# Transformer layer: two gated FFNs, state-space and attention mixing, final norm

A Trainium2 kernel in Tile, and a series of changes to it. Each change is traced through the code, then its result is given.

The kernel runs a gated FFN, a mixing stage with a state-space branch and windowed attention, a second gated FFN and a final norm, with the residual kept in eight tiles `self.x`. Most weights come by `nc.sync` DMA into `wraw`, ScalarE and VectorE, in a few places GpSimd, split them into high and low parts, and `mm3` makes three matmuls of the parts into a PSUM tile. In the second FFN the first four hidden tiles are plain products; the other 18 go two at a time through `pair`, which makes seven products on quarter blocks held in `self.xq`, filled by the steps that `quarters` returns. The pools give three slots per tag in `wp`, 43 slots of `m2`, eight PSUM tiles `ps`, and two slots each for the tags "big" and "u4". The code shown sets no semaphore by hand: Tile derives the waits from the order in which the code reads and writes each tile.

## The inputs

The reference program's inputs, by name, type and shape:

~~~text
x: float32 [1, 512, 1024]
ffn1_norm: float32 [1, 1024]
ffn1_w_gate: float32 [1, 1024, 2816]
ffn1_w_up: float32 [1, 1024, 2816]
ffn1_w_down: float32 [1, 2816, 1024]
mix_norm: float32 [1, 1024]
w_in: float32 [1, 1024, 1280]
ssm_A_re: float32 [1, 32, 64]
ssm_A_im: float32 [1, 32, 64]
ssm_log_dt: float32 [1, 32]
ssm_B_re: float32 [1, 32, 64, 16]
ssm_B_im: float32 [1, 32, 64, 16]
ssm_C_re: float32 [1, 32, 16, 64]
ssm_C_im: float32 [1, 32, 16, 64]
ssm_D: float32 [1, 512]
ssm_w_glu: float32 [1, 512, 512]
ssm_b_glu: float32 [1, 512]
attn_sinks: float32 [1, 8]
ssm_out_norm: float32 [1, 512]
attn_out_norm: float32 [1, 512]
w_out: float32 [1, 1024, 1024]
ffn2_norm: float32 [1, 1024]
ffn2_w_gate: float32 [1, 1024, 2816]
ffn2_w_up: float32 [1, 1024, 2816]
ffn2_w_down: float32 [1, 2816, 1024]
final_norm: float32 [1024]
~~~

## The kernel

This version passes the check below. Parts that the changes do not touch are left out, as marked.

~~~python
from contextlib import ExitStack
import numpy as np
import concourse.bacc as bacc
import concourse.bass as bass
import concourse.tile as tile
from concourse import mybir
from concourse.bass_utils import run_bass_kernel_spmd
F32 = mybir.dt.float32
F32R = mybir.dt.float32r
I32 = mybir.dt.int32
AF = mybir.ActivationFunctionType
ALU = mybir.AluOpType
AX = mybir.AxisListType
P = 128
D = 1024
L = 512
KT = D // P
DFF = 2816
NF = DFF // P
NG = 32
NP = NG // 2
SC = 16
T = 8
NCH = L // T
NH = 8
HD = 64
HALF = 8
EPS = 1e-6
FGROUPS = {1: ((0, 6), (6, 12), (12, 17), (17, 22)), 2: ((0, 4), (4, 10), (10, 14), (14, 18), (18, 22))}
HEADS = [0, 1, 4, 5, 2, 3, 6, 7]
TAIL_EARLY = 0
PR_AT = (0, 0, 1)
PRB_AT = (0, 1, 3)
NCL = 4
SCALED = -1.0 / 8192.0
RND = 12582912.0
ORDER = ("R0 K0 U1 K1 U0 R1 u0 U2 U3 u1 k0 l0 C0 u2 u3 P0 l1 t0 C1 P1 C2 L0 C3 q0 q3 Y0 q2 q1 Q2 Y1 Z0 Q0 Q1 "
         "S4 S0 Q3 E4 S5 S1 S2 E0 E1 S3 E2 T0 Z1 E5 E3 S6 E6 T1 G0 G1 T2 T5 G2 V0 G3 N0 T3 S7 E7 T4 V1 T6 O0 "
         "D0 V2 T7 D1 D2 D3 V3 W0 M0 O1 W1 O2 W2 M1 O3 W3 X0 W4 N1 w2 W5 w0 X1 X2 X3 X4 W6 x0 w1 x1 w4 w3 w5 "
         "X5 X6 x2 w6 W7 x3 X7 x4 w7 x5 x6 x7")
ENGINES = ("higlu1=G hiout00=G loglu1=G loout00=G lowq3=G pt01=V pt11=V pt20=A pt21=V pt30=A pt31=V pt41=V "
         "pt51=V ql1=G ql3=G ro00=G ro02=G ro10=G ro11=V rope83=G s0000=G s0001=G s0010=G s0100=G s0101=G "
         "s1011=G s1111=G y001=A y011=A yh000=V yh100=V yh101=V yh111=V yl000=G yl010=G yl110=G zi0=V zr0=V "
         "zr1=V")
PIO2 = [float.fromhex("0x1.92p+0"), float.fromhex("0x1.fb4p-12"), float.fromhex("0x1.4442d18469899p-24")]
def lay_out(inp):
    g = {n: np.asarray(a, dtype=a.dtype) for n, a in inp.items()}
    c = np.ascontiguousarray
    out = {}
    out["xT"] = c(g["x"].reshape(L, D).T.reshape(KT, P, L))
    def wtiles(w):
        k, m = w.shape
        return w.reshape(k // P, P, m // P, P).transpose(2, 1, 0, 3)
    for i in (1, 2):
        gt = wtiles(g[f"ffn{i}_w_gate"][0])
        up = wtiles(g[f"ffn{i}_w_up"][0])
        out[f"wgu{i}"] = c(np.stack([gt, up], axis=1))
        out[f"wd{i}"] = c(wtiles(g[f"ffn{i}_w_down"][0]))
    gu = out.pop("wgu2")
    out["wgu2"] = c(gu[:NCL])
    pr = gu[NCL:].reshape((NF - NCL) // 2, 2, 2, P, 2, 4 * P)
    out["wgs2"] = c(pr.transpose(0, 2, 1, 3, 4, 5).reshape((NF - NCL) // 2, 2, 2, P, 8 * P))
    f0 = FGROUPS[2][-1][0]
    out["wdt"] = c(g["ffn2_w_down"][0, f0 * P:].reshape(NF - f0, P, D))
    out["wd2"] = c(out["wd2"][:, :, :f0])
    out["gfin"] = c(np.tile(g["final_norm"][None, :], (P, 1)))
    w_in = g["w_in"][0]
# ... lines 68 to 74 left out
    def cols(v):
        return v.reshape(-1, P).T
    out["gains"] = c(np.concatenate(
        [cols(g["ffn1_norm"][0]), cols(g["mix_norm"][0]), cols(g["ffn2_norm"][0]), cols(g["final_norm"]),
         cols(g["ssm_out_norm"][0]), cols(g["attn_out_norm"][0]), cols(g["ssm_b_glu"][0]),
         np.tile(g["attn_sinks"][0][HEADS][None, :], (P, 1))], axis=1))
    def dup(a):
        return np.tile(a.T, (2, 1))
    out["sprm"] = c(np.concatenate(
        [dup(g["ssm_A_re"][0]), dup(g["ssm_A_im"][0]), np.tile(g["ssm_log_dt"][0][None, :], (P, 1))], axis=1))
    def pairs(a):
        return a.reshape(NP, 2 * 64, SC).transpose(1, 0, 2).reshape(P, NP * SC)
    out["sB"] = c(np.concatenate([pairs(g["ssm_B_re"][0]), pairs(g["ssm_B_im"][0])], axis=1))
    cre = g["ssm_C_re"][0].transpose(2, 0, 1)
    cim = g["ssm_C_im"][0].transpose(2, 0, 1)
# ... lines 90 to 101 left out
    inv = np.float32(500000.0) ** (-np.arange(HALF, dtype=np.float32) * np.float32(2.0) / np.float32(16.0))
    ang = np.arange(L, dtype=np.float32)[:, None] * inv.astype(np.float32)[None, :]
    cs, sn = np.cos(ang.astype(np.float64)), np.sin(ang.astype(np.float64))
    tab = np.concatenate([cs, cs, -sn, sn], axis=1).astype(np.float32)
    tab = tab.reshape(4, P, 32).transpose(1, 0, 2).reshape(P, 128)
    q = np.arange(P)[:, None]
    s = np.arange(2 * P)[None, :]
    diff = q + P - s
    mask = np.where((diff >= 0) & (diff < P), 0.0, -1e30)
    sgn = np.where(np.arange(P) < 64, 1.0, -1.0)[:, None]
    out["cst"] = c(np.concatenate([np.eye(P), np.ones((P, P)), tab, mask, sgn], axis=1).astype(np.float32))
    return out
class Body:
    def __init__(self, ctx, tc, d, out):
        self.tc, self.nc, self.d, self.out = tc, tc.nc, d, out
        self.small = []
        self.chain = {}
        self.engines = dict(kv.split("=") for kv in ENGINES.split())
        self.cp = ctx.enter_context(tc.tile_pool(name="cp", bufs=1))
        self.wp = ctx.enter_context(tc.tile_pool(name="wp", bufs=3))
        self.tp = ctx.enter_context(tc.tile_pool(name="tp", bufs=2))
        self.m2p = ctx.enter_context(tc.tile_pool(name="m2p", bufs=43))
        self.pp = ctx.enter_context(tc.tile_pool(name="pp", bufs=8, space=bass.MemoryType.PSUM))
        self.dp = ctx.enter_context(tc.tile_pool(name="dp", bufs=1, space=bass.MemoryType.DRAM))
    def eng(self, key, default="V"):
        nc = self.nc
        return {"V": nc.vector, "G": nc.gpsimd, "A": nc.scalar}[self.engines.get(key, default)]
    def copy(self, key, out, x, default="A"):
        e = self.eng(key, default)
        (e.copy if e is self.nc.scalar else e.tensor_copy)(out, x)
    def m2(self, dt=F32, name="m2"):
        return self.m2p.tile([P, 512], dt, name=name, tag="m2")
    def ps(self, name="ps"):
        return self.pp.tile([P, 512], F32, name=name, tag="ps")
    def tiny(self, n, name, dt=F32):
        return self.tp.tile([P, n], dt, name=name)
    def weight_tiles(self):
        return (self.wp.tile([P, 1024], F32, name="wraw"), self.wp.tile([P, 1024], F32R, name="whi"),
                self.wp.tile([P, 1024], F32R, name="wlo"))
    def weight_part(self, tiles, src, c0, c1, key=""):
        raw, hi, lo = (t[:, c0:c1] for t in tiles)
        self.nc.sync.dma_start(raw, src[:, c0:c1])
        self.copy("hi" + key, hi, raw)
        self.eng("lo" + key).tensor_tensor(lo, raw, hi.bitcast(F32), op=ALU.subtract)
    def weight(self, src, cols, key=""):
        t = self.weight_tiles()
        self.weight_part(t, src, 0, cols, key)
        return t[1][:, :cols], t[2][:, :cols]
    def mm3(self, out, wh, wl, xh, xl, start, stop, **kw):
        mm = self.nc.tensor.matmul
        mm(out, wh, xh, start=start, stop=False, **kw)
        mm(out, wh, xl, start=False, stop=False, **kw)
        mm(out, wl, xh, start=False, stop=stop, **kw)
        if self.small:
            self.small.pop(0)()
    def drain(self):
        while self.small:
            self.small.pop(0)()
    def split_gain(self, x, g):
        nc = self.nc
        hi = self.m2(F32R, "hi")
        nc.scalar.activation(hi, x, AF.Copy, scale=g)
        lo = self.m2(F32R, "lo")
        nc.vector.scalar_tensor_tensor(lo, x, g, hi.bitcast(F32), op0=ALU.mult, op1=ALU.subtract)
        return hi, lo
    def split(self, x):
        nc = self.nc
        hi = self.m2(F32R, "hi")
        nc.scalar.copy(hi, x)
        lo = self.m2(F32R, "lo")
        nc.vector.tensor_tensor(lo, x, hi.bitcast(F32), op=ALU.subtract)
        return hi, lo
    def rsqrt(self, v, n):
        nc = self.nc
        y = self.tiny(n, "rs_y")
        nc.vector.tensor_scalar(y.bitcast(I32), v.bitcast(I32), -0.5, 1597463007.0, op0=ALU.mult, op1=ALU.add)
        for i in range(3):
# ... lines 179 to 182 left out
            z = self.tiny(n, "rs_y") if i < 2 else self.tp.tile([P, n], F32, name="rs_o", bufs=4)
# ... lines 184 to 189 left out
        def mm(tt, i):
            nc.tensor.matmul(pr[:, tt:tt + 1], pieces[i][:, tt * P:(tt + 1) * P], self.ones[:, 0:1],
                             start=(i == 0), stop=(i == len(pieces) - 1))
        def last():
            v = self.tiny(4, "rs_v")
            nc.vector.tensor_scalar(v, pr[:, 0:4], 1.0 / dim, EPS, op0=ALU.mult, op1=ALU.add)
            done(self.rsqrt(v, 4))
# ... lines 197 to 217 left out
        def __init__(self, b):
            self.b, self.acc, self.n = b, None, 0
            self.pieces = []
        def add(self, x, last=False):
            b = self.b
            sq = b.m2(name="sq")
            b.nc.scalar.activation(sq, x, AF.Square)
            if self.acc is None:
                self.acc = sq
            else:
                b.nc.gpsimd.tensor_tensor(self.acc, self.acc, sq, op=ALU.add)
            if last:
                self.pieces = [self.acc]
    def consts(self):
        nc = self.nc
        self.cst = self.cp.tile([P, 641], F32, name="cst")
        self.gains = self.cp.tile([P, 52], F32, name="gains")
# ... lines 235 to 244 left out
    def start(self):
        nc = self.nc
        self.prenorm(self.g_ffn1)
        self.x = [self.cp.tile([P, 512], F32, name=f"x{k}") for k in range(KT)]
# ... lines 249 to 258 left out
    def first_norm(self):
        self.nc.sync.dma_start(self.cst, self.d["cst"])
        self.ones_r = self.cp.tile([P, P], F32R, name="ones_r")
        self.nc.vector.tensor_copy(self.ones_r, self.ones)
        for k in range(KT):
            self.ss.add(self.x[k], last=(k == KT - 1))
        self.norm_tok()
    def warm_up(self):
        nc = self.nc
        z = self.m2(mybir.dt.bfloat16, "zero")
        nc.vector.memset(z, 0.0)
        nc.scalar.activation(self.tiny(1, "warm"), z[:, 0:1], AF.Silu)
        ps = self.ps("warm")
        for _ in range(8):
            nc.tensor.matmul(ps, z[:, 0:P], z, start=True, stop=True)
    def prenorm(self, g):
        self.xg = []
        self.ss = self.SumSq(self)
        self.next_gain = g
    def prenorm_tile(self, m):
        g = self.next_gain
        if g is not None:
            self.xg.append(self.split_gain(self.x[m], g[:, m:m + 1]))
        self.ss.add(self.x[m], last=(m == KT - 1))
    def norm_tok(self):
        self.rstd_tok(self.ss.pieces, D, lambda r: setattr(self, "rtok", r))
    def norm_bcast(self):
        self.drain()
        self.R = self.rstd_bcast(self.rtok)
    def activate(self, pg, pu):
        nc = self.nc
        g = self.m2(name="g")
        nc.vector.tensor_tensor(g, pg, self.R, op=ALU.mult)
        s = self.m2(name="s")
        nc.scalar.activation(s, g, AF.Silu)
        u = self.m2(name="u")
        nc.vector.tensor_tensor(u, pu, self.R, op=ALU.mult)
        a = self.m2(name="a")
        nc.vector.tensor_tensor(a, s, u, op=ALU.mult)
        return self.split(a)
    def first_pair(self, i, wgu, xg):
        if i == 1:
            ws = self.first
            cuts = [(k, k + 1) for k in range(KT)]
        else:
            ws = [self.weight(wgu[0, gu].rearrange("p k m -> p (k m)"), 1024) for gu in range(2)]
            cuts = [(0, KT - 1), (KT - 1, KT)]
        pair = [self.ps("gu") for _ in range(2)]
        for k0, k1 in cuts:
            if i == 2 and k1 == KT:
                self.norm_tok()
            for (wh, wl), ps in zip(ws, pair):
                for k in range(k0, k1):
                    self.mm3(ps, wh[:, k * P:(k + 1) * P], wl[:, k * P:(k + 1) * P], xg[k][0], xg[k][1],
                             k == 0, k == KT - 1)
        return pair
    def ffn(self, i, next_gain, extra):
        nc = self.nc
        xg = self.xg
        wgu, wd = self.d[f"wgu{i}"], self.d[f"wd{i}"]
        def background():
            if extra:
                extra.pop(0)()
        groups = FGROUPS[i]
        hooks = {(1, 1): self.first_norm, (2, 1): self.norm_bcast}
        ready = max(hooks)[0]
        for gi, (f0, f1) in enumerate(groups):
            acts = []
            pend = []
            for f in range(f0, f1):
                if f == 0:
                    pend.append(self.first_pair(i, wgu, xg))
                    continue
                pair = []
                for gu in range(2):
                    wh, wl = self.weight(wgu[f, gu].rearrange("p k m -> p (k m)"), 1024)
                    ps = self.ps("gu")
                    for k in range(KT):
                        self.mm3(ps, wh[:, k * P:(k + 1) * P], wl[:, k * P:(k + 1) * P], xg[k][0], xg[k][1],
                                 k == 0, k == KT - 1)
                    pair.append(ps)
                    hook = hooks.get((f, gu))
                    if hook:
                        hook()
                    else:
                        background()
                pend.append(pair)
                while pend and f >= ready:
                    acts.append(self.activate(*pend.pop(0)))
            last = gi == len(groups) - 1
            if last:
                self.prenorm(next_gain)
            nf = f1 - f0
            for m in range(KT):
                wh, wl = self.weight(wd[m, :, f0:f1].rearrange("p k m -> p (k m)"), nf * P)
                ps = self.ps("dn")
                for j in range(nf):
                    self.mm3(ps, wh[:, j * P:(j + 1) * P], wl[:, j * P:(j + 1) * P], acts[j][0], acts[j][1],
                             j == 0, j == nf - 1)
                nc.vector.scalar_tensor_tensor(self.x[m], ps, 0.5, self.x[m], op0=ALU.mult, op1=ALU.add)
                if last:
# ... lines 360 to 362 left out
        while extra:
            extra.pop(0)()
    def down(self, wd, f0, f1, acts, after):
        nf = f1 - f0
        for m in range(KT):
            wh, wl = self.weight(wd[m, :, f0:f1].rearrange("p k m -> p (k m)"), nf * P)
            ps = self.ps("dn")
            for j in range(nf):
                self.mm3(ps, wh[:, j * P:(j + 1) * P], wl[:, j * P:(j + 1) * P], acts[j][0], acts[j][1],
                         j == 0, j == nf - 1)
            self.nc.vector.scalar_tensor_tensor(self.x[m], ps, 0.5, self.x[m], op0=ALU.mult, op1=ALU.add)
            after()
    def quarters(self):
        nc, cp = self.nc, self.cp
        V, A, G = nc.vector, nc.scalar, nc.gpsimd
        h = []
        def scaled():
            for k in range(KT):
                t = self.m2(name="h")
                V.scalar_tensor_tensor(t, self.x[k], self.g_ffn2[:, k:k + 1], self.R, op0=ALU.mult, op1=ALU.mult)
                h.append((t[:, 0:256], t[:, 256:512]))
        big = [cp.tile([P, 4, 1024], F32R, name="xq", tag="big", bufs=2) for _ in range(2)]
        homes = [b[:, i] for b in big for i in range(4)]
        homes += [cp.tile([P, 1024], F32R, name="xr", tag="rce", bufs=3) for _ in range(3)]
        homes += [cp.tile([P, 1024], F32R, name="xu", tag="u4", bufs=2) for _ in range(2)]
        homes += [cp.tile([P, 1024], F32R, name="xx")]
        names = ("b11", "b21", "b22", "t1", "n2", "t3", "t4")
        self.xq = {n: [t.rearrange("p (k c) -> p k c", k=4) for t in homes[2 * i:2 * i + 2]]
                   for i, n in enumerate(names)}
        def split(n, ks, x, sign):
            hi, lo = (t[:, ks] for t in self.xq[n])
            if sign > 0:
                A.copy(hi, x)
                V.tensor_tensor(lo, x, hi.bitcast(F32), op=ALU.subtract)
            else:
                A.mul(hi, x, -1.0)
                V.scalar_tensor_tensor(lo, x, -1.0, hi.bitcast(F32), op0=ALU.mult, op1=ALU.subtract)
        def sums(ks):
            e, d, t2, t4 = (self.m2(name=n).rearrange("p (k c) -> p k c", k=2) for n in ("qe", "qd", "q2", "q4"))
            for i, k in enumerate(ks):
                (b11, b12), (b21, b22) = h[k], h[k + 4]
                G.tensor_tensor(e[:, i], b12, b11, op=ALU.subtract)
                G.tensor_tensor(t2[:, i], b22, e[:, i], op=ALU.subtract)
                G.tensor_tensor(d[:, i], b22, b12, op=ALU.subtract)
                G.tensor_tensor(t4[:, i], t2[:, i], b21, op=ALU.subtract)
            sl = slice(ks[0], ks[0] + 2)
            return [("n2", sl, t2, -1), ("t1", sl, e, -1), ("t3", sl, d, 1), ("t4", sl, t4, 1)]
        todo = []
        def plain(n, row, col):
            for k in range(4):
                split(n, k, h[4 * row + k][col], 1)
        def combos(i):
            for t in todo[i]:
                split(*t)
        return [scaled, lambda: todo.append(sums((0, 1))), lambda: todo.append(sums((2, 3))),
                lambda: plain("b11", 0, 0), lambda: plain("b21", 1, 0), lambda: combos(0), lambda: combos(1),
                lambda: plain("b22", 1, 1)]
    def pair_weights(self, j, gu):
        nc = self.nc
        src = self.d["wgs2"][j, gu]
        raw = self.wp.tile([P, 1024], F32, name="wraw")
        nc.sync.dma_start(raw, src[0])
        a = [[raw[:, i * 512:(i + 1) * 512] for i in range(2)], [self.m2(name="wb") for _ in range(2)]]
        for i in range(2):
            nc.sync.dma_start(a[1][i], src[1][:, i * 512:(i + 1) * 512])
        s = [self.m2(name=f"s{n}") for n in range(4)]
        add = lambda o, x, y: nc.gpsimd.tensor_tensor(o, x, y, op=ALU.add)
        add(s[0], a[1][0], a[1][1])
        add(s[1], s[0], a[0][0])
        add(s[2], a[0][0], a[1][0])
        add(s[3], s[1], a[0][1])
        return [a[0][0], a[0][1], s[1], s[0], s[2], s[3], a[1][1]]
    def chained(self, key, f):
        with ExitStack() as st:
            if key in self.chain:
                st.enter_context(self.tc.issue_after(self.chain[key].ins))
            self.chain[key] = f()
    def pair(self, j):
        nc = self.nc
        V, A = nc.vector, nc.scalar
        ws = [self.pair_weights(j, gu) for gu in range(2)]
        xs = ("b11", "b21", "n2", "t1", "t3", "b22", "t4")
        bank = ("a", "b", "a", "c", "a", "c", "a")
        new = (1, 1, 0, 1, 0, 0, 0)
        ps = [{}, {}]
        ab = [(self.m2(name="fa"), self.m2(name="fb")) for _ in range(2)]
        for n in range(7):
            if j == (NF - NCL) // 2 - 1 and n == 5:
                self.tail_weights(0)
            for gu in range(2):
                if gu == 0:
                    parts, cs = [self.wp.tile([P, 1024], F32R, name=f"{x}{n}", tag=x) for x in ("whi", "wlo")], slice(0, 512)
                else:
                    cs = slice(512, 1024)
                wh, wl = (t[:, cs] for t in parts)
                self.chained("A", lambda: A.copy(wh, ws[gu][n]))
                self.chained("V", lambda: V.tensor_tensor(wl, ws[gu][n], wh.bitcast(F32), op=ALU.subtract))
                if new[n]:
                    ps[gu][bank[n]] = self.ps("gu" + bank[n])
                o = ps[gu][bank[n]][:, 0:256]
                xh, xl = self.xq[xs[n]]
                for k in range(4):
                    self.mm3(o, wh[:, k * P:(k + 1) * P], wl[:, k * P:(k + 1) * P], xh[:, k], xl[:, k],
                             bool(new[n]) and k == 0, k == 3, skip_group_check=True)
                fa, fb = ab[gu]
                a, b, c = (ps[gu][x][:, 0:256] if x in ps[gu] else None for x in "abc")
                c11, c12, c21, c22 = fa[:, 0:256], fa[:, 256:512], fb[:, 0:256], fb[:, 256:512]
                if n == 0:
                    A.copy(c11, a)
                elif n == 1:
                    V.tensor_tensor(c11, b, c11, op=ALU.add)
                elif n == 2:
                    A.copy(c12, a)
                elif n == 3:
                    A.copy(c22, c)
                elif n == 4:
                    V.tensor_tensor(c22, a, c22, op=ALU.add)
                elif n == 5:
                    V.tensor_tensor(c12, c, c12, op=ALU.add)
                    if gu == 0:
                        A.activation(fa, fa, AF.Silu)
                    else:
                        V.tensor_tensor(fa, fa, ab[0][0], op=ALU.mult)
                elif gu == 0:
                    A.activation(c21, a, AF.Silu, scale=-1.0)
                    A.activation(c22, c22, AF.Silu, scale=-1.0)
                else:
                    ga = ab[0][1]
                    V.scalar_tensor_tensor(c22, c22, -1.0, ga[:, 256:512], op0=ALU.mult, op1=ALU.mult)
                    V.scalar_tensor_tensor(c21, a, -1.0, ga[:, 0:256], op0=ALU.mult, op1=ALU.mult)
        return [self.split(t) for t in ab[1]]
    def ffn2(self):
        xg, wgu, wd = self.xg, self.d["wgu2"], self.d["wd2"]
        prep, acts, pend = [], [], []
        for gi, (f0, f1) in enumerate(FGROUPS[2]):
            acts = []
            f = f0
            while f < f1:
                if f >= NCL:
                    acts += self.pair((f - NCL) // 2)
                    f += 2
                    continue
                if f == 0:
                    pend.append(self.first_pair(2, wgu, xg))
                else:
                    got = []
                    for gu in range(2):
                        wh, wl = self.weight(wgu[f, gu].rearrange("p k m -> p (k m)"), 1024)
                        ps = self.ps("gu")
                        for k in range(KT):
                            self.mm3(ps, wh[:, k * P:(k + 1) * P], wl[:, k * P:(k + 1) * P], xg[k][0], xg[k][1],
                                     k == 0, k == KT - 1)
                        got.append(ps)
                        if (f, gu) == (1, 0):
                            self.norm_bcast()
                            prep = self.quarters()
                        if len(prep) > 6:
                            prep.pop(0)()
                    pend.append(got)
                    while pend:
                        acts.append(self.activate(*pend.pop(0)))
                f += 1
            if gi == len(FGROUPS[2]) - 1:
                self.tail_weights(1)
                return self.tail(f0, acts)
            self.down(wd, f0, f1, acts, lambda: prep and prep.pop(0)())
    def prep_steps(self):
        nc, cp, tp, d = self.nc, self.cp, self.tp, self.d
        V, G = nc.vector, nc.gpsimd
        steps = []
        def step(f):
            steps.append(f)
            return f
        S = self
        def tt(out, a, b, op, eng=None):
            (eng or V).tensor_tensor(out, a, b, op=op)
        def ts(out, a, s1, op0, s2=None, op1=None):
            if s2 is None:
                V.tensor_scalar(out, a, s1, None, op0=op0)
            else:
                V.tensor_scalar(out, a, s1, s2, op0=op0, op1=op1)
        def stt(out, a, s, b, op0, op1):
            V.scalar_tensor_tensor(out, a, s, b, op0=op0, op1=op1)
        scr = {}
        def t32(name):
            if name not in scr:
                if scr.get("n", 16) == 16:
                    scr["tile"] = self.m2(name="scr")
                    scr["n"] = 0
                scr[name] = scr["tile"][:, scr["n"] * NG:(scr["n"] + 1) * NG]
                scr["n"] += 1
            return scr[name]
        def rint(out, a, scale):
            t = self.tiny(NG, "s_rint")
            ts(t, a, scale, ALU.mult, RND, ALU.add)
            ts(out, t, RND, ALU.subtract)
        def poly(out, r, cs, first):
            p = self.tiny(NG, "s_pl")
            ts(p, r, cs[0], ALU.mult)
            for cc in cs[1:]:
                q = self.tiny(NG, "s_pl")
                stt(q, p, cc, r, ALU.add, ALU.mult)
                p = q
            ts(out, p, first, ALU.add)
        def exp(out, x):
# ... lines 568 to 579 left out
            k2 = t32("k2")
            tt(k2, k, k1, ALU.subtract)
            for kk in (k1, k2):
                b = t32("2k1" if kk is k1 else "2k2")
# ... lines 584 to 587 left out
        prm = cp.tile([P, 3 * NG], F32, name="s_prm")
        are, aim, ldt = (prm[:, i * NG:(i + 1) * NG] for i in range(3))
        ar, ai, er, cs_, sn_, zr, zi = (cp.tile([P, NG], F32, name=f"s_{n}")
                                        for n in ("ar", "ai", "er", "c", "s", "zr", "zi"))
        @step
        def _():
            nc.sync.dma_start(prm, d["sprm"])
            dt = t32("dt")
            exp(dt, ldt)
            x = t32("x")
            tt(x, are, dt, ALU.mult)
            S.phi = t32("phi")
            tt(S.phi, aim, dt, ALU.mult)
            exp(er, x)
# ... lines 602 to 656 left out
        pr = {n: cp.tile([P, NP], F32, name=f"p_{n}") for n in ("ar", "ai", "er", "c", "s", "zr", "zi")}
        @step
        def _():
            for n, src in (("ar", ar), ("ai", ai), ("er", er), ("c", cs_), ("s", sn_), ("zr", zr), ("zi", zi)):
                v = src.rearrange("p (q g) -> p q g", g=2)
                for g2 in range(2):
                    V.tensor_copy(pr[n][g2 * 64:g2 * 64 + 64], v[g2 * 64:g2 * 64 + 64, :, g2])
        def big(name):
            return cp.tile([P, 4096], F32, name=name, tag="big", bufs=2)
        S.big = big
        aB = big("aB").rearrange("p (r q s c) -> p r q s c", r=2, q=NP, s=T)
        def bc(v, n):
            k = v.shape[1]
            return v.rearrange("p (q o) -> p q o", o=1).broadcast_to([P, k, n])
        def half(t, i):
            return t[:, i * 256:(i + 1) * 256].rearrange("p (q c) -> p q c", q=NP)
# ... lines 673 to 687 left out
            def f():
                arb, aib = bc(pr["ar"], SC), bc(pr["ai"], SC)
                x, y = aB[:, 0, :, s + 1], aB[:, 1, :, s + 1]
                t = S.m2(name="tB")
                t2 = S.m2(name="tB2")
                tt(half(t, 0), x, arb, ALU.mult, G)
                tt(half(t, 1), y, aib, ALU.mult, G)
                tt(aB[:, 0, :, s], half(t, 0), half(t, 1), ALU.subtract, G)
                tt(half(t2, 0), y, arb, ALU.mult, G)
                tt(half(t2, 1), x, aib, ALU.mult, G)
                tt(aB[:, 1, :, s], half(t2, 0), half(t2, 1), ALU.add, G)
# ... lines 699 to 703 left out
        def matv(r, q4):
            def f():
                ps = S.ps("tV")
                for i in range(4):
                    q = q4 * 4 + i
                    nc.tensor.transpose(ps[:, i * P:(i + 1) * P], aB[:, r, q].rearrange("p s c -> p (s c)"), S.ident)
                (nc.scalar.copy if q4 % 2 else V.tensor_copy)(S.matV[r][:, q4 * 512:(q4 + 1) * 512], ps)
            return f
# ... lines 712 to 714 left out
        dz = S.dp.tile([SC, NG, 15, SC], F32, name="dz")
# ... lines 716 to 726 left out
            def mm(q, r, c):
                nc.tensor.matmul(st["ps"][:, q * 32:(q + 1) * 32], aB[:, r, q].rearrange("p s c -> p (s c)"),
                                 c[:, q * 32:(q + 1) * 32], start=(r == 0), stop=(r == 1))
# ... lines 730 to 744 left out
        S.rho, S.ec, S.es = (cp.tile([P, NP, NCH], F32, name=n, tag="rce", bufs=3) for n in ("rho", "ec", "es"))
# ... lines 746 to 778 left out
            def f():
                c, s = st["c"], st["s"]
                cb, sb = bc(c, n), bc(s, n)
                e, i = S.ec[:, :, 0:n], S.es[:, :, 0:n]
                v = [S.m2(name=f"tE{j}")[:, :NP * n].rearrange("p (q n) -> p q n", q=NP) for j in range(4)]
                tt(v[0], e, cb, ALU.mult, G)
                tt(v[1], i, sb, ALU.mult, G)
                tt(S.ec[:, :, n:2 * n], v[0], v[1], ALU.subtract, G)
                tt(v[2], e, sb, ALU.mult, G)
                tt(v[3], i, cb, ALU.mult, G)
                tt(S.es[:, :, n:2 * n], v[2], v[3], ALU.add, G)
                if 2 * n < NCH:
                    st["c"], st["s"] = square(c, s)
# ... lines 792 to 809 left out
            def f():
                arb, aib = bc(ar, SC), bc(ai, SC)
                x, y = st["x"], st["y"]
                xn = S.matC[:, :, T - j]
                t = [S.m2(name=f"tC{i}").rearrange("p (g c) -> p g c", c=SC) for i in range(2)]
                tt(t[0], x, arb, ALU.mult, G)
                tt(t[1], y, aib, ALU.mult, G)
                tt(xn, t[0], t[1], ALU.add, G)
                if j < T:
                    t = [S.m2(name=f"tC{i}").rearrange("p (g c) -> p g c", c=SC) for i in range(2)]
                    yn = S.m2(name="Y").rearrange("p (g c) -> p g c", c=SC)
                    tt(t[0], y, arb, ALU.mult, G)
                    tt(t[1], x, aib, ALU.mult, G)
                    tt(yn, t[0], t[1], ALU.subtract, G)
                    st["y"] = yn
                st["x"] = xn
# ... lines 826 to 829 left out
    def load_matT(self, _):
        self.matT = self.big("matT").rearrange("p (g x) -> p g x", g=NG)
        zv = self.dz.rearrange("c g b e -> c g (b e)")
        for j in range(T):
            self.nc.sync.dma_start(self.matT[j * SC:(j + 1) * SC], zv[:, :, j * SC:(j + T) * SC])
    def mixing(self):
        nc, d = self.nc, self.d
        V, A, G, PE = nc.vector, nc.scalar, nc.gpsimd, nc.tensor
        xg = self.xg
        self.du = self.dp.tile([512, 512], F32, name="du")
# ... lines 840 to 855 left out
        def u_mm(m):
            wh, wl = self.weight(d["wu"][m].rearrange("p k m -> p (k m)"), 1024, f"u{m}")
            pu[m] = self.ps("pu")
            for k in range(KT):
                self.mm3(pu[m], wh[:, k * P:(k + 1) * P], wl[:, k * P:(k + 1) * P], xg[k][0], xg[k][1],
                         k == 0, k == KT - 1)
        def norm(i):
            (self.norm_bcast if i else self.norm_tok)()
# ... lines 864 to 877 left out
        def k_out(_):
            for t in range(4):
                r = self.rtok[:, t:t + 1]
                ps = hold["wkv"][t]
                kt = self.tp.tile([P, 2, HD], F32, name="kt", bufs=4)
# ... lines 883 to 932 left out
        def ssm_add(m):
            t = self.m2(name="ot")
            V.tensor_tensor(t, po[0, m], self.Rs, op=ALU.mult)
            self.eng(f"w{m}", "G").tensor_tensor(self.x[m], t, self.x[m], op=ALU.add)
        def attn_add(m):
            if m == 0:
                self.prenorm(self.g_ffn2)
            t = self.m2(name="ot")
            V.tensor_tensor(t, po[1, m], self.Ra, op=ALU.mult)
            self.eng(f"x{m}").tensor_tensor(self.x[m], t, self.x[m], op=ALU.add)
            self.prenorm_tile(m)
# ... lines 944 to 951 left out
    def u_out(self, m, ps):
        u = self.m2(name="u")
        self.nc.vector.tensor_tensor(u.rearrange("p (s n) -> p s n", s=T), ps.rearrange("p (n s) -> p s n", s=T),
                                     self.R.rearrange("p (n s) -> p s n", s=T), op=ALU.mult)
        self.nc.sync.dma_start(self.du[m * P:(m + 1) * P], u)
    def u_load(self, h):
        duv = self.du.rearrange("(g c) (s n) -> s c g n", c=SC, s=T)
        U = self.cp.tile([P, 16, NCH], F32, name="U", tag="u4", bufs=2)
        for s in range(T):
            self.nc.sync.dma_start(U[s * SC:(s + 1) * SC], duv[s][:, h * 16:(h + 1) * 16])
        self.U[h] = U
    def apply_rope(self, t, tt, nh):
        V = self.eng(f"rope{nh}{tt}")
        cc = self.rope[:, tt, 0:16].rearrange("p (o e) -> p o e", o=1).broadcast_to([P, nh, 16])
        sn = self.rope[:, tt, 16:32].rearrange("p (o e) -> p o e", o=1)
        a = self.tp.tile([P, nh, 16], F32, name="ra")
        b = self.tp.tile([P, nh, 16], F32, name="rb")
# ... lines 969 to 972 left out
    def ssm_state(self, h):
        nc = self.nc
        V, G, PE = nc.vector, nc.gpsimd, nc.tensor
        U = self.U[h]
# ... lines 977 to 1012 left out
    def ssm_out(self, h):
        nc = self.nc
        A, V, PE = nc.scalar, nc.vector, nc.tensor
        U = self.U[h]
        yg = self.cp.tile([P, T, 8, SC], F32, name="yg", tag="u4", bufs=2)
# ... lines 1018 to 1031 left out
    def ssm_out_t(self, h):
        nc = self.nc
        A, V, PE = nc.scalar, nc.vector, nc.tensor
# ... lines 1035 to 1067 left out
    def ssm_rstd(self, i):
        if i == 0:
            self.rstd_tok(self.ss_ssm.pieces, 512, lambda r: setattr(self, "rs", r))
        else:
            self.drain()
            self.Rs = self.rstd_bcast(self.rs)
    def ssm_split(self, m):
        self.s2[m] = self.split_gain(self.y2[m], self.g_ssm[:, m:m + 1])
    def attn_rstd(self, i):
        if i == 0:
            v = self.tiny(4, "ra_v")
            self.nc.vector.tensor_scalar(v, self.ssq, 1.0 / 512, EPS, op0=ALU.mult, op1=ALU.add)
            self.ra = self.rsqrt(v, 4)
        else:
            self.Ra = self.rstd_bcast(self.ra)
    def scores(self, i):
        b, half = divmod(i, 2)
        nc = self.nc
        V, PE = nc.vector, nc.tensor
        W = P if b == 0 else 2 * P
        k0 = max(b - 1, 0) * P
        mask = self.mask[:, 2 * P - W:]
        tiny = lambda n: self.tp.tile([P, 4], F32, name=n, bufs=6)
# ... lines 1091 to 1113 left out
    def softmax(self, i):
        b, half = divmod(i, 2)
        nc = self.nc
        V, A = nc.vector, nc.scalar
        W = P if b == 0 else 2 * P
        sc, ng, ds = self.sc[i]
        tiny = lambda n: self.tp.tile([P, 4], F32, name=n, bufs=6)
        sums, es, den = tiny("sums"), tiny("es"), tiny("den")
        prs = []
        for pr, s in enumerate(sc):
            p = self.m2(name="pr")
            for j in range(2):
                c = pr * 2 + j
                A.activation(p[:, j * 256:j * 256 + W], s[:, j * 256:j * 256 + W], AF.Exp, bias=ng[:, c:c + 1],
                             accum_out=sums[:, c:c + 1])
            prs.append(p)
        A.activation(es, ds, AF.Exp)
        V.tensor_tensor(den, sums, es, op=ALU.add)
        if half == 0:
            self.rec[b] = self.tp.tile([P, NH], F32, name="rec", bufs=4)
        V.reciprocal(self.rec[b][:, half * 4:half * 4 + 4], den)
        self.probs[i] = prs
    def probs_t(self, i):
# ... lines 1137 to 1139 left out
        W = nk * P
        pts = []
        for pr, p in enumerate(self.probs[i]):
            ps = self.ps("pt")
            for j in range(2):
# ... lines 1145 to 1147 left out
            pt = self.m2(name="pt")
            self.copy(f"pt{i}{pr}", pt[:, :2 * W], ps[:, :2 * W], "VA"[pr])
            pts.append(pt)
        self.pts[i] = pts
    def values(self, b):
        nc = self.nc
        V, A, PE = nc.vector, nc.scalar, nc.tensor
        nk = 1 if b == 0 else 2
        k0 = max(b - 1, 0)
        po = self.ps("po")
        for n, h in enumerate(HEADS):
            pt = self.pts[2 * b + n // 4][(n % 4) // 2]
            kv = h // 4
            for kb in range(nk):
                c = ((n % 2) * nk + kb) * P
                PE.matmul(po[:, n * HD:(n + 1) * HD], pt[:, c:c + P], self.v[:, k0 + kb, kv * HD:(kv + 1) * HD],
                          start=(kb == 0), stop=(kb == nk - 1))
        ya = self.m2(name="ya")
# ... lines 1166 to 1169 left out
    def attn_out(self, b):
# ... lines 1171 to 1175 left out
        for n in range(4):
            k = HEADS[2 * n] // 2
            g = self.g_attn[:, k:k + 1]
            hi, lo = (a[:, b * P:(b + 1) * P] for a in self.attn[k])
            nc.scalar.activation(hi, ps[:, n * P:(n + 1) * P], AF.Copy, scale=g)
            nc.vector.scalar_tensor_tensor(lo, ps[:, n * P:(n + 1) * P], g, hi.bitcast(F32),
                                           op0=ALU.mult, op1=ALU.subtract)
    def tail_weights(self, half):
        nc = self.nc
        wd = self.d["wdt"]
        nf = wd.shape[0]
        cs = slice(half * 512, (half + 1) * 512)
        raws = []
        for j in range(0, nf, 2):
            raws.append(self.wp.tile([P, 2, 512], F32, name="wraw"))
            nc.sync.dma_start(raws[-1], wd[j:j + 2, :, cs].rearrange("j p c -> p j c"))
        if half == 0:
            self.tail_w = [[None, None] for _ in range(nf)], [[None, None] for _ in range(nf)]
            b = self.cp.tile([P, 2, 2, 2, 512], F32R, name="tailw", tag="big", bufs=2)
            homes = [[b[:, n, i] for n in range(2)] for i in range(nf // 2)]
        else:
            homes = [[self.wp.tile([P, 2, 512], F32R, name=n) for n in ("whi", "wlo")] for _ in raws]
        for i, (hi, lo) in enumerate(homes):
            raw = raws[i]
            self.chained("A", lambda: nc.scalar.activation(hi, raw, AF.Copy, scale=0.5))
            self.chained("V", lambda: nc.vector.scalar_tensor_tensor(lo, raw, 0.5, hi.bitcast(F32), op0=ALU.mult,
                                                                     op1=ALU.subtract))
            for jj in range(2):
                self.tail_w[0][2 * i + jj][half] = hi[:, jj]
                self.tail_w[1][2 * i + jj][half] = lo[:, jj]
    def tail(self, f0, acts):
        nc = self.nc
        nf = NF - f0
        his, los = self.tail_w
        gb = self.cp.tile([P, D], F32, name="gb", tag="u4", bufs=2)
        nc.sync.dma_start(gb, self.d["gfin"])
        nc.vector.tensor_scalar(gb, gb, SCALED, None, op0=ALU.mult)
        po, xt = {}, {}
        for tb in range(2):
            for c in range(2):
# ... lines 1216 to 1226 left out
                else:
                    xt[tb, c] = self.m2(name="xt")
                    nc.scalar.copy(xt[tb, c], ps)
        dn = {}
        def down(m, js):
            if m not in dn:
                dn[m] = self.ps("dn")[:, 0:256]
            for j in js:
                hf, c = m // 4, slice(m % 4 * P, (m % 4 + 1) * P)
                self.mm3(dn[m], his[j][hf][:, c], los[j][hf][:, c], acts[j][0][:, 0:256], acts[j][1][:, 0:256],
                         j == 0, j == nf - 1)
        early = TAIL_EARLY
        for m in range(early):
            down(m, range(nf - 1))
        acc = None
        xs = []
        for m in range(KT):
            down(m, range(nf - 1 if m < early else 0, nf))
            x = self.x[m][:, 0:256]
            nc.vector.tensor_tensor(x, dn[m], x, op=ALU.add)
            sq = self.m2(name="sq")[:, 0:256]
            nc.scalar.activation(sq, x, AF.Square)
            xs.append(self.m2(name="xs")[:, 0:256])
            nc.scalar.activation(xs[m], x, AF.Copy, scale=self.g_fin[:, m:m + 1])
            if m == 0:
                acc = sq
            elif m < KT - 1:
                nc.vector.tensor_tensor(acc, acc, sq, op=ALU.add)
        def rstd_t():
            v = self.tiny(2, "rs_v2")
            for tt in range(2):
                pr = self.ps("pr")
                for n, s in enumerate((acc, sq)):
                    ins = nc.tensor.matmul(pr[:, 0:1], s[:, tt * P:(tt + 1) * P], self.ones[:, 0:1],
                                           start=(n == 0), stop=(n == 1))
                nc.vector.tensor_scalar(v[:, tt:tt + 1], pr[:, 0:1], 1.0 / D, EPS, op0=ALU.mult, op1=ALU.add)
            self.rt = self.rsqrt(v, 2)
            return ins
        def bcast_t():
            dg = self.m2(name="dg")[:, 0:256]
            for tt in range(2):
                nc.vector.tensor_scalar(dg[:, tt * P:(tt + 1) * P], self.ident, self.rt[:, tt:tt + 1], None, op0=ALU.mult)
            prb = self.ps("prb")[:, 0:256]
            ins = nc.tensor.matmul(prb, self.ones, dg, start=True, stop=True)
            rb = self.m2(name="rb")[:, 0:256]
            nc.scalar.copy(rb, prb)
            for m in range(KT):
                o = self.m2(name="o")[:, 0:256]
# ... lines 1275 to 1324 left out
def kernel(**inputs):
    arrs = lay_out(inputs)
    nc = bacc.Bacc("TRN2", target_bir_lowering=False, num_devices=1)
    d = {n: nc.dram_tensor(n, a.shape, F32, kind="ExternalInput").ap() for n, a in arrs.items()}
    out = [nc.dram_tensor("out0", (KT, P, 256), F32, kind="ExternalOutput").ap(),
           nc.dram_tensor("out1", (2, P, D), F32, kind="ExternalOutput").ap()]
# ... lines 1331 to 1342 left out
~~~

## The check

Each version is built for the chip and then run in the instruction-level simulator with its race detector on. The run must end, and the outputs must be finite and agree with the reference within bounds. A version can fail by a data race (a PSUM bank conflict among them), a semaphore race, a deadlock, NaN or inf, wrong values, a read of memory that it has not written, or a refusal by the build. The simulator fills memory that was never written with NaN and refuses most reads of bytes that still belong to an earlier tile. Tile gives a tile its slot at its first write; tiles of one tag take their slots in the order in which the code first writes them, while other ready work may be reordered; a deadlock over slots is found when the kernel is built.

## Change 1, to the kernel above

~~~diff
--- before.py
+++ after.py
@@ -516,8 +516,6 @@
                         if (f, gu) == (1, 0):
                             self.norm_bcast()
                             prep = self.quarters()
-                        if len(prep) > 6:
-                            prep.pop(0)()
                     pend.append(got)
                     while pend:
                         acts.append(self.activate(*pend.pop(0)))
~~~

The change removes the two `prep.pop(0)()` calls that ran beside the matmuls at f = 1, so that every step from `quarters` is run by the callback of the first `down`. Two things are to be checked: whether all steps that write `self.xq` run before the first `pair` reads it, and whether `scaled` reads each `self.x[k]` before `down` adds to it.

`quarters` returns eight steps: `scaled`, two calls of `sums`, three of `plain` and two of `combos`. With the pops at f = 1 gone, all eight are still in `prep` when group (0, 4) calls `self.down`. Its loop `for m in range(KT)` calls `after()` eight times, one step per call in list order. The first `pair` is reached at f = 4, in the next group. All of `self.xq` is therefore written before it is read, "b22" last at m = 7.

Each trip of `down` first issues `scalar_tensor_tensor(self.x[m], ps, 0.5, self.x[m], ...)` and then `after()`. At m = 0, `self.x[0]` has received half of the product over f = 0 to 3 before `scaled` reads it, and Tile keeps that write ahead of that read. So `h[0]` is made from the altered residual, while `self.R` and `h[1]` to `h[7]` belong to the old one.

`h[0]` enters "b11" and, through `sums((0, 1))`, "t1", "n2", "t3" and "t4". All nine pairs, 18 of the 22 hidden tiles, multiply a wrong block of 128 channels.

Verdict: it gives wrong values.

Result: the version gave wrong values.

~~~text
output 0 (1, 512, 1024): relative error 3.837e-01 (under 2e-2 is asked for); farthest at (0, 85, 613): -25.834306716918945 for -72.2914047241211
~~~

## Change 2, to the kernel above

~~~diff
--- before.py
+++ after.py
@@ -26,7 +26,7 @@
 HD = 64
 HALF = 8
 EPS = 1e-6
-FGROUPS = {1: ((0, 6), (6, 12), (12, 17), (17, 22)), 2: ((0, 4), (4, 10), (10, 14), (14, 18), (18, 22))}
+FGROUPS = {1: ((0, 6), (6, 12), (12, 17), (17, 22)), 2: ((0, 6), (6, 12), (12, 18), (18, 22))}
 HEADS = [0, 1, 4, 5, 2, 3, 6, 7]
 TAIL_EARLY = 0
 PR_AT = (0, 0, 1)
@@ -115,7 +115,6 @@
     def __init__(self, ctx, tc, d, out):
         self.tc, self.nc, self.d, self.out = tc, tc.nc, d, out
         self.small = []
-        self.chain = {}
         self.engines = dict(kv.split("=") for kv in ENGINES.split())
         self.cp = ctx.enter_context(tc.tile_pool(name="cp", bufs=1))
         self.wp = ctx.enter_context(tc.tile_pool(name="wp", bufs=3))
@@ -420,11 +419,10 @@
     def pair_weights(self, j, gu):
         nc = self.nc
         src = self.d["wgs2"][j, gu]
-        raw = self.wp.tile([P, 1024], F32, name="wraw")
-        nc.sync.dma_start(raw, src[0])
-        a = [[raw[:, i * 512:(i + 1) * 512] for i in range(2)], [self.m2(name="wb") for _ in range(2)]]
-        for i in range(2):
-            nc.sync.dma_start(a[1][i], src[1][:, i * 512:(i + 1) * 512])
+        raw = [self.wp.tile([P, 1024], F32, name="wraw") for _ in range(2)]
+        for f in range(2):
+            nc.sync.dma_start(raw[f], src[f])
+        a = [[r[:, i * 512:(i + 1) * 512] for i in range(2)] for r in raw]
         s = [self.m2(name=f"s{n}") for n in range(4)]
         add = lambda o, x, y: nc.gpsimd.tensor_tensor(o, x, y, op=ALU.add)
         add(s[0], a[1][0], a[1][1])
@@ -432,11 +430,6 @@
         add(s[2], a[0][0], a[1][0])
         add(s[3], s[1], a[0][1])
         return [a[0][0], a[0][1], s[1], s[0], s[2], s[3], a[1][1]]
-    def chained(self, key, f):
-        with ExitStack() as st:
-            if key in self.chain:
-                st.enter_context(self.tc.issue_after(self.chain[key].ins))
-            self.chain[key] = f()
     def pair(self, j):
         nc = self.nc
         V, A = nc.vector, nc.scalar
@@ -447,16 +440,12 @@
         ps = [{}, {}]
         ab = [(self.m2(name="fa"), self.m2(name="fb")) for _ in range(2)]
         for n in range(7):
-            if j == (NF - NCL) // 2 - 1 and n == 5:
-                self.tail_weights(0)
             for gu in range(2):
                 if gu == 0:
-                    parts, cs = [self.wp.tile([P, 1024], F32R, name=f"{x}{n}", tag=x) for x in ("whi", "wlo")], slice(0, 512)
-                else:
-                    cs = slice(512, 1024)
-                wh, wl = (t[:, cs] for t in parts)
-                self.chained("A", lambda: A.copy(wh, ws[gu][n]))
-                self.chained("V", lambda: V.tensor_tensor(wl, ws[gu][n], wh.bitcast(F32), op=ALU.subtract))
+                    parts = [self.wp.tile([P, 1024], F32R, name=x) for x in ("whi", "wlo")]
+                wh, wl = (t[:, gu * 512:(gu + 1) * 512] for t in parts)
+                A.copy(wh, ws[gu][n])
+                V.tensor_tensor(wl, ws[gu][n], wh.bitcast(F32), op=ALU.subtract)
                 if new[n]:
                     ps[gu][bank[n]] = self.ps("gu" + bank[n])
                 o = ps[gu][bank[n]][:, 0:256]
@@ -501,6 +490,8 @@
                 if f >= NCL:
                     acts += self.pair((f - NCL) // 2)
                     f += 2
+                    if gi == len(FGROUPS[2]) - 1 and f == f1 - 2:
+                        self.tail_weights(0)
                     continue
                 if f == 0:
                     pend.append(self.first_pair(2, wgu, xg))
@@ -516,8 +507,9 @@
                         if (f, gu) == (1, 0):
                             self.norm_bcast()
                             prep = self.quarters()
-                        if len(prep) > 6:
-                            prep.pop(0)()
+                        for _ in range(2):
+                            if prep:
+                                prep.pop(0)()
                     pend.append(got)
                     while pend:
                         acts.append(self.activate(*pend.pop(0)))
@@ -525,7 +517,7 @@
             if gi == len(FGROUPS[2]) - 1:
                 self.tail_weights(1)
                 return self.tail(f0, acts)
-            self.down(wd, f0, f1, acts, lambda: prep and prep.pop(0)())
+            self.down(wd, f0, f1, acts, lambda: None)
     def prep_steps(self):
         nc, cp, tp, d = self.nc, self.cp, self.tp, self.d
         V, G = nc.vector, nc.gpsimd
@@ -1185,21 +1177,25 @@
         wd = self.d["wdt"]
         nf = wd.shape[0]
         cs = slice(half * 512, (half + 1) * 512)
-        raws = []
-        for j in range(0, nf, 2):
-            raws.append(self.wp.tile([P, 2, 512], F32, name="wraw"))
-            nc.sync.dma_start(raws[-1], wd[j:j + 2, :, cs].rearrange("j p c -> p j c"))
         if half == 0:
             self.tail_w = [[None, None] for _ in range(nf)], [[None, None] for _ in range(nf)]
+            self.tail_raw = []
+            for j in range(0, nf, 2):
+                raw = self.wp.tile([P, 2, 512], F32, name="wraw")
+                nc.sync.dma_start(raw, wd[j:j + 2, :, cs].rearrange("j p c -> p j c"))
+                self.tail_raw.append(raw)
+            homes = [[self.wp.tile([P, 2, 512], F32R, name=n) for n in ("whi", "wlo")] for j in range(0, nf, 2)]
+        else:
+            for j in range(0, nf, 2):
+                raw = self.wp.tile([P, 2, 512], F32, name="wraw")
+                nc.sync.dma_start(raw, wd[j:j + 2, :, cs].rearrange("j p c -> p j c"))
+                self.tail_raw.append(raw)
             b = self.cp.tile([P, 2, 2, 2, 512], F32R, name="tailw", tag="big", bufs=2)
             homes = [[b[:, n, i] for n in range(2)] for i in range(nf // 2)]
-        else:
-            homes = [[self.wp.tile([P, 2, 512], F32R, name=n) for n in ("whi", "wlo")] for _ in raws]
         for i, (hi, lo) in enumerate(homes):
-            raw = raws[i]
-            self.chained("A", lambda: nc.scalar.activation(hi, raw, AF.Copy, scale=0.5))
-            self.chained("V", lambda: nc.vector.scalar_tensor_tensor(lo, raw, 0.5, hi.bitcast(F32), op0=ALU.mult,
-                                                                     op1=ALU.subtract))
+            raw = self.tail_raw.pop(0)
+            nc.scalar.activation(hi, raw, AF.Copy, scale=0.5)
+            nc.vector.scalar_tensor_tensor(lo, raw, 0.5, hi.bitcast(F32), op0=ALU.mult, op1=ALU.subtract)
             for jj in range(2):
                 self.tail_w[0][2 * i + jj][half] = hi[:, jj]
                 self.tail_w[1][2 * i + jj][half] = lo[:, jj]
~~~

The change regroups the second FFN into three sixes and a last four, runs `prep` two steps at a time, removes `chained`, loads pair weights wholly into `wraw`, and swaps the homes of the tail weights. Two things are to be checked: whether three slots each of `wraw`, `whi` and `wlo` suffice for `pair` and `tail_weights`, and whether every `prep` step runs before the first `pair` reads `self.xq`.

One `pair` writes four `wraw` tiles into three slots; the fourth, `raw[1]` of gu = 1, waits for `raw[0]` of gu = 0. That tile is read by the adds of gu = 0 and by its splits at n = 0 and n = 1. Those splits write `whi` and `wlo`, and the matmuls of n = 0 need only the two `raw[0]` tiles, so nothing on this path waits for the fourth load. `fa`, an `m2` tile first written at n = 0, does wait behind the sums of gu = 1, but no weight split needs it, and the splits of n = 1 may be scheduled ahead of it. One `whi` and one `wlo` serve both gu of an n.

`tail_weights(0)` runs at f = 20, before the last pair, and keeps two slots each of `whi` and `wlo` until `tail`; its two `wraw` tiles are freed by its own splits. The last pair turns over the third, freed by the matmuls of one n before the next. The second half lives in `tailw`, in a "big" slot that the last pair's reads of `self.xq` free.

The loop `for _ in range(2)` runs at f = 1 and f = 2 for both gu: four times two pops, all eight steps. The first `pair` is at f = 4. `scaled` runs at f = 1, before any `down` writes `self.x`.

Verdict: it passes the check.

Result: the version passed the check.

## Change 3, on top of change 2

~~~diff
--- before.py
+++ after.py
@@ -441,18 +441,14 @@
         ab = [(self.m2(name="fa"), self.m2(name="fb")) for _ in range(2)]
         for n in range(7):
             for gu in range(2):
-                if gu == 0:
-                    parts = [self.wp.tile([P, 1024], F32R, name=x) for x in ("whi", "wlo")]
-                wh, wl = (t[:, gu * 512:(gu + 1) * 512] for t in parts)
-                A.copy(wh, ws[gu][n])
-                V.tensor_tensor(wl, ws[gu][n], wh.bitcast(F32), op=ALU.subtract)
+                wh, wl = self.split(ws[gu][n])
                 if new[n]:
                     ps[gu][bank[n]] = self.ps("gu" + bank[n])
                 o = ps[gu][bank[n]][:, 0:256]
                 xh, xl = self.xq[xs[n]]
                 for k in range(4):
                     self.mm3(o, wh[:, k * P:(k + 1) * P], wl[:, k * P:(k + 1) * P], xh[:, k], xl[:, k],
-                             bool(new[n]) and k == 0, k == 3, skip_group_check=True)
+                             bool(new[n]) and k == 0, k == 3)
                 fa, fb = ab[gu]
                 a, b, c = (ps[gu][x][:, 0:256] if x in ps[gu] else None for x in "abc")
                 c11, c12, c21, c22 = fa[:, 0:256], fa[:, 256:512], fb[:, 0:256], fb[:, 256:512]
~~~

The change makes `pair` split its weights into `m2` tiles through `self.split` instead of `whi` and `wlo`, and drops `skip_group_check=True` from its matmuls. Two things are to be checked: whether the `m2` slots cover the extra split tiles beside those already live, and whether matmuls that add to banks "a" and "c" after an earlier `stop` are accepted without that argument.

In the first `pair`, `pair_weights` asks for two `wraw` tiles per gu. Both of gu = 0 and `raw[0]` of gu = 1 fill the three slots, so `raw[1]` of gu = 1 waits. `add(s[0], a[1][0], a[1][1])` of gu = 1 waits for that load. Its output is an `m2` tile, and the `hi` of `self.split(ws[0][0])` is now an `m2` tile as well, written later in the code. Tiles of one tag are first written in code order, so the splits wait for the sums of gu = 1, however many of the 43 slots are free.

The circle closes there. `raw[0]` of gu = 0 is freed only after its splits at n = 0 and n = 1, `raw[1]` of gu = 0 after n = 6, and `raw[0]` of gu = 1 after its own sums and splits. No slot returns, and the fourth load never starts.

The second point is not reached: n = 0 ends bank "a" with its stop, and n = 2 enters it with start false and the check on. The circle stops the splits of n = 0, so no matmul of n = 2 is ever placed.

Verdict: it deadlocks.

Result: the version deadlocked.

~~~text
DeadlockException: Deadlock detected!
Tile wraw_5702 (needed by I-5704, InstDMACopy from kernel.py::424) is waiting for a slot of tag 'wraw' (without tag= or offset=, a tile's tag is its name) of pool 'wp' (bufs=3); all of that tag's slots are held by wraw_5689, wraw_5690, wraw_5701.
Tile gb_8890 (needed by I-8891, InstDMACopy from kernel.py::1203) is waiting for a slot of tag 'u4' of pool 'cp' (bufs=2); all of that tag's slots are held by xu_5403, xu_5404.
If the tiles on a line above must be live at the same time, raise bufs= for their tag or give some of them another tag.
  line 1323, in kernel: with tile.TileContext(nc, schedule_with_timeline_sim=True) as tc, ExitStack() as ctx:
~~~

## Change 4, on top of change 2

~~~diff
--- before.py
+++ after.py
@@ -419,10 +419,11 @@
     def pair_weights(self, j, gu):
         nc = self.nc
         src = self.d["wgs2"][j, gu]
-        raw = [self.wp.tile([P, 1024], F32, name="wraw") for _ in range(2)]
-        for f in range(2):
-            nc.sync.dma_start(raw[f], src[f])
-        a = [[r[:, i * 512:(i + 1) * 512] for i in range(2)] for r in raw]
+        raw = self.wp.tile([P, 1024], F32, name="wraw")
+        nc.sync.dma_start(raw, src[0])
+        a = [[raw[:, i * 512:(i + 1) * 512] for i in range(2)], [self.m2(name="wb") for _ in range(2)]]
+        for i in range(2):
+            nc.sync.dma_start(a[1][i], src[1][:, i * 512:(i + 1) * 512])
         s = [self.m2(name=f"s{n}") for n in range(4)]
         add = lambda o, x, y: nc.gpsimd.tensor_tensor(o, x, y, op=ALU.add)
         add(s[0], a[1][0], a[1][1])
@@ -441,11 +442,7 @@
         ab = [(self.m2(name="fa"), self.m2(name="fb")) for _ in range(2)]
         for n in range(7):
             for gu in range(2):
-                if gu == 0:
-                    parts = [self.wp.tile([P, 1024], F32R, name=x) for x in ("whi", "wlo")]
-                wh, wl = (t[:, gu * 512:(gu + 1) * 512] for t in parts)
-                A.copy(wh, ws[gu][n])
-                V.tensor_tensor(wl, ws[gu][n], wh.bitcast(F32), op=ALU.subtract)
+                wh, wl = self.split(ws[gu][n])
                 if new[n]:
                     ps[gu][bank[n]] = self.ps("gu" + bank[n])
                 o = ps[gu][bank[n]][:, 0:256]
~~~

The change loads the second block of pair weights into two `wb` tiles of `m2` instead of a second `wraw`, and splits weights through `self.split`. Two things are to be checked: whether the 43 `m2` slots hold the `wb`, sum and split tiles beside the other live tiles, and whether the entries of `a` still name the same halves of `src`.

A pair now writes four `wb` and eight sum tiles into `m2`, then `fa` and `fb` for two gu, and two tiles per split. In a group of six at most four earlier hidden tiles hold results, eight tiles. That makes 12 + 4 + 2 + 8 = 26 of 43 slots that only this pair or its group's `down` can free. The splits and sums of gu = 0 and gu = 1 share one tag and its order, with the sums of gu = 1 ahead of the first `hi`. Those sums need one `wraw` tile per gu, two of three slots, and their `wb` tiles, none of which waits for a split of this pair.

`a[0]` is the two 512-column halves of `raw`, loaded from `src[0]`. `a[1][i]` is loaded from `src[1][:, i * 512:(i + 1) * 512]`, the same half that a slice of the second `wraw` named, so the seven returned entries keep their meaning. `self.split` makes the same copy and subtraction on 512 columns, and the four `k` slices of `wh` and `wl` fit in them.

Verdict: it passes the check.

Result: the version passed the check.

## Change 5, on top of change 4

~~~diff
--- before.py
+++ after.py
@@ -431,6 +431,11 @@
         add(s[2], a[0][0], a[1][0])
         add(s[3], s[1], a[0][1])
         return [a[0][0], a[0][1], s[1], s[0], s[2], s[3], a[1][1]]
+    def chained(self, key, f):
+        with ExitStack() as st:
+            if key in self.chain:
+                st.enter_context(self.tc.issue_after(self.chain[key].ins))
+            self.chain[key] = f()
     def pair(self, j):
         nc = self.nc
         V, A = nc.vector, nc.scalar
@@ -442,7 +447,11 @@
         ab = [(self.m2(name="fa"), self.m2(name="fb")) for _ in range(2)]
         for n in range(7):
             for gu in range(2):
-                wh, wl = self.split(ws[gu][n])
+                if gu == 0:
+                    parts = [self.wp.tile([P, 1024], F32R, name=x) for x in ("whi", "wlo")]
+                wh, wl = (t[:, gu * 512:(gu + 1) * 512] for t in parts)
+                A.copy(wh, ws[gu][n])
+                V.tensor_tensor(wl, ws[gu][n], wh.bitcast(F32), op=ALU.subtract)
                 if new[n]:
                     ps[gu][bank[n]] = self.ps("gu" + bank[n])
                 o = ps[gu][bank[n]][:, 0:256]
@@ -504,9 +513,8 @@
                         if (f, gu) == (1, 0):
                             self.norm_bcast()
                             prep = self.quarters()
-                        for _ in range(2):
-                            if prep:
-                                prep.pop(0)()
+                        if len(prep) > 6:
+                            prep.pop(0)()
                     pend.append(got)
                     while pend:
                         acts.append(self.activate(*pend.pop(0)))
@@ -514,7 +522,7 @@
             if gi == len(FGROUPS[2]) - 1:
                 self.tail_weights(1)
                 return self.tail(f0, acts)
-            self.down(wd, f0, f1, acts, lambda: None)
+            self.down(wd, f0, f1, acts, lambda: prep and prep.pop(0)())
     def prep_steps(self):
         nc, cp, tp, d = self.nc, self.cp, self.tp, self.d
         V, G = nc.vector, nc.gpsimd
~~~

The change adds a `chained` method, returns the weight splits of `pair` to `whi` and `wlo`, and moves most `prep` steps into the callback of `down`. Two things are to be checked: whether the `whi` and `wlo` slots left beside `tail_weights(0)` suffice for the last `pair`, and whether every part of `self.xq` is written before the first `pair` of group (0, 6) reads it.

`tail_weights(0)` is called when f reaches 20, after the pair at f = 18. Its homes are two `whi` and two `wlo` tiles, held until `tail`. The last pair takes one of each tag per n for both gu, and the matmuls of n free it for n + 1, so the third slot is enough. `chained` is defined but nothing calls it.

`prep` starts with eight steps. The test `len(prep) > 6` pops `scaled` at (1, 0) and `sums((0, 1))` at (1, 1), then fails with six left. Those two steps write `h` and four `m2` tiles, nothing of `self.xq`. The other six wait for the callback of `down`, which group (0, 6) calls only after f = 4 has entered `pair`.

At n = 0 that pair's matmuls read `self.xq["b11"]`, which lies in the first `xq` tile of tag "big". `plain("b11", 0, 0)` stands at the second callback, later in the code, so there is no write for the read to wait on. The "big" slots served `aB` and `matT` before, and the matmul reads bytes that still belong to such an earlier tile.

Verdict: it reads memory that it has not written, or goes out of bounds.

Result: the version read memory that it had not written, or went out of bounds.

~~~text
RuntimeError: Attempt to read data for sbuf tensor xq_5398 (id: 1085) accessed memory that's potentially conflicting with
  - matT_3957 (line 662, 
~~~
